# A change to a kernel

A Trainium2 kernel in raw Bass. Each change is traced through the code before it is run; then its result is given, and at the end why.

## The inputs

From the reference program:

~~~python
D_MODEL = 2048
BATCH = 1
SEQ = 256
DEPTH = 2
D_MIX = D_MODEL
HEAD_DIM = 128
N_HEADS_A = 8
N_HEADS_B = 8
D_A = N_HEADS_A * HEAD_DIM
D_B = N_HEADS_B * HEAD_DIM
IDX_HEADS = 16
IDX_DIM = 64
TOPK_MAX = 256
Q_BLOCK = 128
RET_CHUNK = 128
N_BUCKETS = 32
MAX_EXACT = 16
MAX_DISTANCE = 128
ROPE_BASE = 10000.0
EPS = 1e-6
IN_SIZES = (D_A, HEAD_DIM, HEAD_DIM, D_A, IDX_HEADS * IDX_DIM, IDX_DIM, IDX_HEADS, D_B, D_B, D_B, D_B)
N_IN = 2 * D_A + 2 * HEAD_DIM + IDX_HEADS * IDX_DIM + IDX_DIM + IDX_HEADS + 4 * D_B
DEPTH_2 = 1
PLE_DIM = 256
D_CONV = D_MODEL // 2
CONV_K = 3
D_REC = D_MODEL // 2
HG_HEAD_DIM = 128
HG_HEADS = D_REC // HG_HEAD_DIM
HG_VDIM = D_REC // HG_HEADS
CHUNK = 64
LB_FLOOR = 1e-30
IN_SPLITS = [D_CONV, D_CONV, D_CONV, D_CONV,
             D_REC, D_REC, D_REC, D_REC,
             D_MODEL, D_MODEL]
IN_COLS = sum(IN_SPLITS)
_drawn_inputs = setup_inputs
def setup_inputs(seed=0):
    out = dict(first_inputs(seed))
    for name, value in second_inputs(seed + 1).items():
        if name != "x":
            out[name + "_2"] = value
    return out
def setup_inputs(seed=0):
    import zlib
    import numpy as np
    out = dict(_drawn_inputs(seed))
    spreads = {}
    factors = {'q_norm_gain': 8.0,
     'k_norm_gain': 8.0,
     'ret_norm_gain': 4.968,
     'norm_mix_g_2': 4.236,
     'hg_norm_g_2': 64.0,
     'ple_norm_g_2': 64.0,
     'final_norm_g_2': 7.743,
     'p_2': 8.0,
     'w_ple_gate_2': 8.0,
     'w_ple_proj_2': 8.0}
    for name, (base, spread) in spreads.items():
        noise = np.random.default_rng([zlib.crc32(name.encode()), seed]).standard_normal(out[name].shape)
        drawn = base * np.exp(spread * noise) if base else spread * noise
        out[name] = __import__('jax').numpy.asarray(drawn.astype(out[name].dtype))
    for name, factor in factors.items():
        out[name] = (out[name] * factor).astype(out[name].dtype)
    return out
~~~

## The kernel

This version passes the check below. Parts that the changes do not touch are left out, as marked.

~~~python
from contextlib import ExitStack, contextmanager
import math
import numpy as np
import concourse.bass as bass
from concourse import mybir
F32 = mybir.dt.float32
F32R = mybir.dt.float32r
BF16 = mybir.dt.bfloat16
I32 = mybir.dt.int32
U8 = mybir.dt.uint8
ALU = mybir.AluOpType
ACT = mybir.ActivationFunctionType
AX = mybir.AxisListType.X
# ... lines 14 to 17 left out
M = S // P
KT = D // P
DEPTH = 2
HD = 128
# ... lines 22 to 29 left out
CH = 512
# ... lines 31 to 63 left out
NV2 = _at
LEVELS = 7
# ... lines 66 to 76 stand in the diff
MOD_AFTER = {2: 2, 6: 3, 9: 4, 12: 5, 16: 6, 20: 7}
LAYER = NCH + 1 + 4 + 4
# ... lines 79 to 104 left out
class Seen:
    def __init__(self, eng, sem, start=0):
        self.eng, self.sem, self.n, self.i, self.per, self.base = eng, sem, start, None, 0, 0
    def next(self, more=1):
        self.n += more
        return self.n + self.base if self.i is None else self.i * self.per + (self.base + self.n)
    def skip(self, n):
        self.n += n
    def ahead(self, n):
        v = self.next(n)
        self.n -= n
        return v
# ... lines 117 to 127 left out
def build(nc, x, c, positions, rel_bias, norm_gain, w_mod, b_mod, w_in, q_norm_gain, k_norm_gain, ret_norm_gain,
# ... lines 129 to 131 left out
    with ctx:
        def sb(name, shape, dt=F32):
            return ctx.enter_context(nc.sbuf_tensor(name, shape, dt))
        def sem(name):
            return ctx.enter_context(nc.semaphore(name))
# ... lines 137 to 139 left out
        proj = sb("proj", [P, M, 8192])
        raw = sb("raw", [P, RAW, 4, CH])
# ... lines 142 to 154 left out
        st = sb("st", [P, 64])
# ... lines 156 to 204 left out
        sq = scr[:, 5376:6016]
# ... lines 206 to 257 left out
        raw_landed = [sem(f"raw_landed{j}") for j in range(RAW)]
        hi_ready = sem("hi_ready")
        raw_read = sem("raw_read")
        mod_read = sem("mod_read")
        split_used = sem("split_used")
        acc_taken = sem("acc_taken")
# ... lines 264 to 273 left out
        gate_rows = sem("gate_rows")
# ... lines 275 to 291 left out
        keys_spread = sem("keys_spread")
        onehot_ready = sem("onehot_ready")
# ... lines 294 to 300 stand in the diff
        rstd_ready = sem("rstd_ready")
        turn_in = sem("turn_in")
# ... lines 303 to 308 left out
        k_turned = sem("k_turned")
        kt_ready = sem("kt_ready")
        qi_turned = sem("qi_turned")
        qit_ready = sem("qit_ready")
        dots_ready = sem("dots_ready")
# ... lines 314 to 395 left out
        wi = [ktiles(w_in[l]) for l in range(DEPTH)]
        wo = [ktiles(w_out[l]) for l in range(DEPTH)]
# ... lines 398 to 404 stand in the diff
        def two(j, col, n):
# ... lines 406 to 425 left out
        SUM_AT, TAKE_AT = {}, {}
        for l in range(DEPTH):
            for k in range(0 if l else FRONT, NCH + 5):
                for x, (n, q, slot) in PLAN[l][k][1].items():
                    if q == 7:
                        SUM_AT[n], TAKE_AT[n] = (l, k, 7), (l, k + 1, 3)
                        if 8 <= k < 11:
                            at = k if x == 1 else k + 1
# ... lines 434 to 439 stand in the diff
                            SUM_AT[n], TAKE_AT[n] = (l, k, 5), None
        SUMS, TAKES = ({v: n for n, v in d.items() if v} for d in (SUM_AT, TAKE_AT))
# ... lines 442 to 444 left out
        @block.sync
# ... lines 446 to 461 stand in the diff
                      .then_inc(raw_landed[slot], 16)
            def vector_rows(name, ap, done):
                o, k = V2[name]
                sp.dma_start(xn[o:o + k, 0, 0, :], ap.rearrange("l (k p) -> (l k) p", p=P)).then_inc(done, 16)
            sp.dma_start(kst[:, :], consts).then_inc(s_const, 16)
# ... lines 467 to 469 left out
            sp.dma_start(xres[:, :, :], x_rows).then_inc(s_x, 16)
            sp.dma_start(vcol[0:96, 0:P], b_mod.rearrange("l (k p) -> (l k) p", p=P)).then_inc(s_vec, 16)
            sp.dma_start(vcol[96:128, 0:P], norm_gain.rearrange("l (k p) -> (l k) p", p=P)).then_inc(s_vec, 16)
# ... lines 473 to 477 left out
            sp.dma_start(xn[o:o + k, 0, 0, :], conv_w_2[0].rearrange("t (k p) -> (t k) p", p=P)).then_inc(s_vec, 16)
            for j in range(2, RAW):
                mod_pair(0, j)
            def pieces(src, col, n, width=CH, kts=4):
                for j in range(RAW):
                    sp.wait_ge(raw_read, free.next(2))
                    sp.dma_start(raw[:, j, 0:kts, 0:width], src(j, col, width)).then_inc(raw_landed[j], 16)
            def land_pair(slot, src):
                sp.wait_ge(raw_read, free.next(2))
                sp.dma_start(raw[:, slot, :, :].rearrange("p (k a) n -> p k (a n)", a=2), src).then_inc(raw_landed[slot], 16)
# ... lines 488 to 500 stand in the diff
                    if l == 0 and k < FRONT:
                        continue
                    rows, mods = PLAN[l][k]
                    w, width = full(wi[l] if k <= NCH else wo[l]), TAIL if g == NCH else CH
                    for j in range(4):
                        if (l, k, j) == (0, FRONT, 0):
                            slot_free(4 * SLOTS)
                        land(rows[j], w(j, g * CH, width), width)
                        if 2 * j + 1 in mods:
                            n, q, slot = mods[2 * j + 1]
                            land_pair(slot, wm[n // 6][:, 2 * q:2 * q + 2, n % 6 * 2 * CH:(n % 6 + 1) * 2 * CH])
                if l == 0:
                    for j in range(RAW):
                        sp.wait_ge(raw_read, free.next(2))
                        sp.dma_start(raw[:, j, 0:2, :], wp2[:, :, j * CH:(j + 1) * CH]).then_inc(raw_landed[j], 16)
            sp.dma_start(lvm[:, :, :], levels).then_inc(s_levels, 16)
# ... lines 517 to 533 left out
        def _(pe):
# ... lines 535 to 559 left out
            def gemm(turns, halves, group, width=CH, side=None, side_per=None, at=None,
# ... lines 561 to 624 left out
            def chunk_halves(n):
                return [(h % SPL, (2 * h, 2 * h + 1)) for h in range(8)] * n
# ... lines 627 to 676 left out
            def look_up(n):
                if n % 4 == 0 and n >= 8:
                    pe.wait_ge(bias_ready, n // 4 - 1)
                pe.wait_ge(onehot_ready, n + 1)
                w = S if n < 16 else P
                for e in range(CH // w):
                    for m in range(w // P):
                        c = (n % 4 * (CH // w) + e) * KPG * NH + m * S
                        for b in range(3):
                            mm = pe.matmul(bias_cols(n)[:, c:c + KPG * NH], onehot[:, n % 4, e * w + m * P:e * w + (m + 1) * P],
# ... lines 687 to 693 stand in the diff
                for u in range(2):
                    c_col = v2("c", 2 * j + u).broadcast_to([P, 32])
                    for b in range(2):
                        g = 32 * (2 * b + u)
# ... lines 698 to 706 stand in the diff
                for j in range(4):
                    mm = pe.matmul(tps[:, 1, 2 * j:2 * j + 2], mrows[:, j * P:(j + 1) * P], picks, start=True, stop=True)
                mm.then_inc(mod_summed, 2)
            def turn_rows(k):
                pe.wait_ge(xs_ready, M * (k // 4 + 1))
                if k:
                    pe.wait_ge(xt_ready, k // 2)
                for e in range(2):
                    for m in range(M):
                        o = e * S + m * P
                        tr = pe.transpose(tps[:, 0, o:o + P], xs[:, m, (k + e) * P:(k + e + 1) * P], ident)
                tr.then_inc(xt_turned, 1)
            def quarter_half(i, g, h):
                if g == 0:
                    t_lo.skip(2)
                    pe.wait_ge(turn_lo, t_lo.ahead(2))
                pe.wait_ge(raw_read, lo.next())
                slot = (2 * FRONT * i + 2 * g + h) % SPL
                for u in range(2):
                    kt = 4 * i + 2 * h + u
                    for m in range(M):
                        hi_m, lo_m = (t[:, kt, m * P:(m + 1) * P] for t in (ht_hi, ht_lo))
                        o = acc[:, g, m, :] if g < 2 else sps[:, m, :]
                        pe.matmul(o, hi_m, w_hi[:, slot, u, :], start=kt == 0, stop=False)
                        pe.matmul(o, hi_m, w_lo[:, slot, u, :], start=False, stop=False)
                        mm = pe.matmul(o, lo_m, w_hi[:, slot, u, :], start=False, stop=kt == KT - 1)
                mm.then_inc(split_used, 1)
# ... lines 734 to 746 left out
            for j in range(24):
# ... lines 748 to 756 left out
                if j == 18:
                    pe.wait_ge(vec_ready, 2)
                    turn_rows(0)
                if j == 22:
                    turn_rows(2)
# ... lines 762 to 782 stand in the diff
            rq, rs, rt = (Seen(pe, s) for s in (rqt_ready, rst_ready, ret_taken))
            rd = Seen(pe, rot_done, 2)
            kr, gt = Seen(pe, k_ready), Seen(pe, gate_rows)
            def index_queries(g):
# ... lines 787 to 790 left out
                tr.then_inc(qi_turned, 1)
            def index_dots(b):
                for e in range(2):
# ... lines 794 to 796 left out
                    pe.matmul(sps[:, e, P:P + S], qt[r, b, P:S], kit[r, :], start=True,
                              stop=True).then_inc(dots_ready, 1)
            def index_start(t, x, first):
                if x == 12:
                    pe.wait_ge(acc_taken, taken.ahead(1))
# ... lines 802 to 804 left out
                    tr.then_inc(k_turned, 1)
# ... lines 806 to 815 left out
                        index_queries(k // 2 + 1)
            def gate_columns(l):
# ... lines 818 to 828 stand in the diff
                    tr.then_inc(k_turned, 1)
            def heads(t, x, first):
                if first and x == 0:
                    pe.wait_ge(kt_ready, ktt.next())
                    pe.wait_ge(mod_taken, m_taken.ahead(1))
# ... lines 834 to 840 stand in the diff
                    if x % 8 == 0:
                        pe.wait_ge(qn_ready, qn.next())
                        for m in range(M):
                            tr = pe.transpose(tps[:, b, m * P:(m + 1) * P], xn[:, b, m, :], ident)
                        tr.then_inc(qn_turned, 1)
                    if x % 8 == 2:
                        pe.wait_ge(qt_ready, qtr.next())
                        pe.wait_ge(y_ready, yr.next())
                        pe.matmul(sps[:, b, 0:P], qt[:, b, 0:P], ktile[:, 0:P], start=True, stop=True)
                        pe.matmul(sps[:, b, P:P + S], qt[:, b, P:S], ktile, start=True,
                                  stop=True).then_inc(scores_ready, 1)
                    if x % 8 == 5:
                        pe.wait_ge(probs_ready, prb.next())
                        for n in range(3):
                            tr = pe.transpose(tps[:, b, n * P:(n + 1) * P], lg[:, b, n * P:(n + 1) * P], ident)
                        tr.then_inc(probs_turned, 1)
                    if x % 8 == 7:
                        pe.wait_ge(pt_ready, ptr.next())
                        v = [proj[:, m, VA:VA + HD] for m in range(M)]
                        pe.matmul(sps[:, b, 0:P], pt[:, b, 0:P], v[0], start=True, stop=True)
                        pe.matmul(sps[:, b, P:S], pt[:, b, P:S], v[0], start=True, stop=False)
                        pe.matmul(sps[:, b, P:S], pt[:, b, S:S + P], v[1], start=False,
                                  stop=True).then_inc(heads_out, 1)
# ... lines 864 to 923 left out
            for l in range(DEPTH):
                if l:
                    pe.wait_ge(mod_taken, m_taken.ahead(1))
                    gemm(1, chunk_halves(2), 8, at=(l, 0), ready=layer_ready)
                if l:
                    gemm(1, chunk_halves(2), 8, at=(l, 2), side=index_start)
                else:
                    gemm(1, chunk_halves(1), 8, at=(l, 3), side=lambda t, x, first: index_start(t, x + 8, first))
                gemm(1, chunk_halves(2), 8, at=(l, 4), side=index)
                gemm(1, chunk_halves(2), 8, at=(l, 6), side=lambda t, x, first: gate_and_keys(l, x))
                gemm(1, chunk_halves(2), 8, at=(l, 8), side=heads)
                gemm(1, chunk_halves(2), 8, at=(l, 10), side=lambda t, x, first: heads(1 + l, x, False))
                gemm(1, chunk_halves(2), 8, at=(l, 12), side=lambda t, x, first: retention(l, x))
                gemm(1, chunk_halves(1), 8, at=(l, 14), width=TAIL, side=last_retention(l))
                if l == 0:
                    gemm(1, chunk_halves(2), 8, at=(l, 15), ready=early_ready,
                         side=late_side(output_columns, gated_outputs(l)))
                    gemm(1, chunk_halves(2), 8, at=(l, 17), side=embedding_turned)
                    pe.wait_ge(p_lo, 1)
                    gemm(1, [(j, (4, 5)) for j in range(4)], 1, reads=2, side=next_layer)
# ... lines 944 to 1064 left out
        def _(act):
# ... lines 1066 to 1075 left out
            slot_free = Seen(act, split_used)
# ... lines 1077 to 1079 left out
            def link(ins):
                ins.then_inc(act_link, 1)
                act.wait_ge(act_link, linked.next())
            linked = Seen(act, act_link)
            def split(turns, nh, group, width=CH, halves=2, evac=None, side=None, side_per=None, at=None,
                      prior=None, flush=True, turning=None, scales=None):
# ... lines 1086 to 1160 left out
            def row_square(m, g, at):
                act.activation(proj[:, m, at + g * CH:at + (g + 1) * CH], xres[:, m, g * CH:(g + 1) * CH], ACT.Square,
                               accum_out=st[:, 56 + 4 * m + g:57 + 4 * m + g]).then_inc(squares_ready, 1)
# ... lines 1164 to 1194 left out
            def turned_rows(k):
                act.wait_ge(xt_turned, k // 2 + 1)
                act.activation(xt(k, 2), tps[:, 0, :], ACT.Copy).then_inc(xt_ready, 1)
            def scaled_rows(i):
                if i == 0:
                    act.wait_ge(rstd_ready, 1)
                for m in range(M):
                    act.activation(xs[:, m, i * CH:(i + 1) * CH], xres[:, m, i * CH:(i + 1) * CH], ACT.Copy,
                                   scale=st[:, 22 + m:23 + m]).then_inc(xs_ready, 1)
            def tiles_high(k):
                act.wait_ge(tiles_formed, k // 2 + 1)
                act.activation(ht_hi[:, k:k + 2, :], xt(k, 2).rearrange("p (e t) -> p e t", e=2), ACT.Copy)\
                   .then_inc(turn_hi, 2)
# ... lines 1208 to 1216 left out
            turned_rows(0)
            bias_out(4)
            scaled_rows(1)
# ... lines 1220 to 1247 stand in the diff
            def embedding_tiles(t, x, first):
                if x == 15:
                    act.wait_ge(p_turned, 1)
                    act.activation(pt_hi, tps[:, 0, :].rearrange("p (k t) -> p k t", t=S), ACT.Copy).then_inc(p_hi, 1)
            def embedding_out(t, x, first):
                if first and x in (0, 1):
                    for c in (2 * x, 2 * x + 1):
                        if c == 0:
                            act.wait_ge(rstd_ready, 4)
                        act.activation(xl[:, 0, c * CH:(c + 1) * CH], xres[:, 0, c * CH:(c + 1) * CH], ACT.Copy,
                                       scale=st[:, 22:23]).then_inc(rows_scaled[0], 1)
                if first and x in (-1, 0, 1, 4):
                    g = (-1, 0, 1, 4).index(x)
                    act.wait_ge(split_used, from_embedding[0] + g + 1)
                    act.activation(emb[:, :, g * CH:(g + 1) * CH], acc[:, (from_embedding[1] + g) % 2, :, :], ACT.Copy)\
                       .then_inc(acc_taken, 1)
            gtu, grd, gout = Seen(act, gate_turned), Seen(act, gate_rows), Seen(act, gate_out)
            def scaled_by_row(o, b, func):
                for m in range(M):
                    r = act.activation(o[:, m, :], acc[:, b, m, :], func, scale=st[:, 22 + m:23 + m])
                r.then_inc(acc_taken, 1)
# ... lines 1269 to 1283 left out
            for l in range(DEPTH):
                first_acc = 2 + LAYER * l
                def index_keys(t, x, first):
# ... lines 1287 to 1293 left out
                    if x == 15:
                        act.wait_ge(k_turned, ktn.next())
                        act.activation(kit, tps[:, 0, 0:S], ACT.Copy).then_inc(kt_ready, 1)
                def index_relu():
                    for e in range(2):
                        act.wait_ge(dots_ready, dr.next())
                        act.activation(sps[:, e, 0:384], sps[:, e, 0:384], ACT.Relu).then_inc(relu_ready, 1)
                def index_queries():
                    act.wait_ge(qi_turned, qtn.next())
# ... lines 1303 to 1308 left out
                def gate_columns():
                    act.wait_ge(gate_turned, gtu.next())
                    act.activation(ttmp[0:KT, P:2 * P], tps[0:KT, 0, 0:P], ACT.Copy).then_inc(gate_rows, 1)
# ... lines 1312 to 1325 stand in the diff
                    if x == 9:
# ... lines 1327 to 1334 stand in the diff
                    for b in range(2):
                        act.wait_ge(probs_turned, pbt.next())
                        act.activation(pt[:, b, :], tps[:, b, 0:384], ACT.Copy).then_inc(pt_ready, 1)
                def heads(t, x, first):
                    n = x % 8
# ... lines 1340 to 1346 stand in the diff
                        for b in range(2):
                            act.wait_ge(qn_turned, qnt.next())
                            act.activation(qt[:, b, :], tps[:, b, 0:S], ACT.Copy, scale=v2("q_norm_gain", l))\
                               .then_inc(qt_ready, 1)
                    if n == 7:
                        for b in range(2):
                            act.wait_ge(max_ready, mx.next())
                            act.activation(lg[:, b, 0:P], lg[:, b, 0:P], ACT.Exp, bias=st[:, 44 + 2 * b:45 + 2 * b],
                                           accum_out=st[:, 48 + 2 * b:49 + 2 * b])
                            act.activation(lg[:, b, P:384], lg[:, b, P:384], ACT.Exp, bias=st[:, 45 + 2 * b:46 + 2 * b],
                                           accum_out=st[:, 49 + 2 * b:50 + 2 * b]).then_inc(probs_ready, 1)
# ... lines 1358 to 1378 left out
                up8, up10 = (to_proj(base=a * CH) for a in (8, 10))
                def up12(g, b):
# ... lines 1381 to 1383 left out
                    act.activation(proj[:, :, 12 * CH + g * CH + cut:12 * CH + (g + 1) * CH], acc[:, b, :, cut:CH],
                                   ACT.Silu).then_inc(acc_taken, 1)
# ... lines 1386 to 1389 left out
                else:
                    act.wait_ge(split_used, SPL + 6 * FRONT + 2)
                    down6(0, 0)
                def front_end(t, x, first):
                    if x == 1:
                        act.wait_ge(split_used, SPL + 6 * FRONT + 4)
                        down6(1, 1)
                    index_keys(t, x + 8, first)
                def third(g, b):
                    act.activation(proj[:, :, 4 * CH:5 * CH], sps[:, :, :], ACT.Copy).then_inc(acc_taken, 1)
                if l:
                    split(1, 16, 8, evac=down4, at=(l, 2), side=index_keys, prior=(down6, 1), flush=False)
                else:
                    split(1, 8, 8, evac=to_proj(base=3 * CH), at=(l, 3), side=front_end, prior=(third, 0), flush=False)
                split(1, 16, 8, evac=down2, at=(l, 4), side=index, prior=(down4, 1), flush=False)
                split(1, 16, 8, evac=ends, at=(l, 6), side=norms, prior=(down2, 1), flush=False)
                if l:
                    act.wait_ge(emb_out, 16)
                split(1, 16, 8, evac=up8, at=(l, 8), side=heads, prior=(ends, 1), flush=False)
                split(1, 16, 8, evac=up10, at=(l, 10), side=lambda t, x, first: heads(1 + l, x, False), prior=(up8, 1),
                      flush=False)
                def first_retention(t, x, first):
                    if x == 1:
                        probs_columns()
                    retention(x)
                split(1, 16, 8, evac=up12, at=(l, 12), side=first_retention,
                      prior=(up10, 1), flush=False)
# ... lines 1417 to 1487 left out
            prior = None
# ... lines 1489 to 1491 left out
            for col, n in W2_PARTS:
# ... lines 1493 to 1496 left out
                if col == GATES:
                    split(n // 2, 16, 8, evac=evac, side=hgrn, side_per={s: 2 for s in (hgt, hgf, hgd1, hgd2, hga, hgo)},
                          prior=prior, flush=False)
                else:
                    split(n // 2, 16, 8, evac=evac, side=first_columns if col == REC else None, prior=prior, flush=False)
                prior = evac, n - 1
# ... lines 1503 to 1532 left out
            for pair, side in zip(CONV_PAIRS, (hgrn_end, None, conv_first, conv_second)):
                evac = conv_evac(pair)
                split(1, 16, 8, evac=evac, side=side, prior=prior, flush=False)
                prior = evac, 1
# ... lines 1537 to 1546 left out
            def end_square(m, g):
                act.activation(proj[:, m, g * CH:(g + 1) * CH], xres[:, m, g * CH:(g + 1) * CH], ACT.Square, scale=D ** -0.5,
                               accum_out=end_sums[:, m, g:g + 1]).then_inc(end_squares, 1)
# ... lines 1550 to 1581 left out
        def _(dve):
# ... lines 1583 to 1591 left out
            def link(ins):
                ins.then_inc(dve_link, 1)
                dve.wait_ge(dve_link, linked.next())
# ... lines 1595 to 1598 left out
            def split(turns, nh, group, width=CH, halves=2, evac=None, side=None, side_per=None, at=None,
# ... lines 1600 to 1606 left out
                def body(t, first):
                    for x in range(nh):
# ... lines 1609 to 1630 left out
                        if at and x % 8 in mods:
                            n, q, slot = mods[x % 8]
# ... lines 1633 to 1714 left out
            m_land = [Seen(dve, s) for s in raw_landed]
# ... lines 1716 to 1737 left out
            root, accs = Seen(dve, root_ready), Seen(dve, acc_taken, 2)
# ... lines 1739 to 1780 left out
            def columns(i):
                at = slice(4 * i, 4 * i + 4)
                dve.wait_ge(mod_summed, m_sum.next(2))
                dve.tensor_tensor(modc_pairs[:, :, at], tps[:, 1, 0:8].rearrange("p (k a) -> p a k", a=2), b_pairs[:, :, at],
                                  ALU.add).then_inc(mod_taken, 2)
                dve.wait_ge(mod_taken, 1 + 2 * (i + 1))
                dve.scalar_tensor_tensor(acol[:, at], modc[:, KT + 4 * i:KT + 4 * i + 4], 1.0,
                                         v1("norm_gain", 4 * i, 4), ALU.add, ALU.mult).then_inc(columns_ready, 1)
            def rows_out(i):
                dve.wait_ge(mod_summed, m_free.next(2))
                dve.wait_ge(mod_read, 8 * (i + 1))
                dve.tensor_copy(mrows, tps[:, 1, :]).then_inc(mod_ready, 1)
            def tiles_low(k):
                dve.wait_ge(turn_hi, t_hi.next(2))
                t_lo.skip(2)
# ... lines 1796 to 1802 stand in the diff
                if j >= 4:
                    dve.wait_ge(onehot_used, j - 3)
                dve.tensor_scalar(onehot[:, j % 4, :], key_cols(j), kst[:, C_NB:C_NB + 1], 0.0, ALU.add, ALU.is_equal)\
# ... lines 1806 to 1811 left out
            def form(k):
                dve.wait_ge(xt_ready, k // 2 + 1)
                for e in range(2):
                    scale, bias_col = of_layer(0)(k + e)
# ... lines 1816 to 1822 stand in the diff
                                  ALU.subtract).then_inc(raw_read, 1)
                own.skip(1)
            for i in range(4):
                rows_out(i)
                columns(i)
# ... lines 1828 to 1838 stand in the diff
            du, rsr, rtk, rrt = Seen(dve, dots_used, 1), Seen(dve, rs_ready), Seen(dve, ret_taken, 2), Seen(dve, ret_root)
            gar, mbr = Seen(dve, ga_ready), Seen(dve, idx_causal)
# ... lines 1841 to 1843 left out
            def gains_of_layer(l):
                dve.wait_ge(mod_taken, mtk.next(12))
                dve.scalar_tensor_tensor(acol[:, l * KT:(l + 1) * KT], modc[:, l * 48 + KT:l * 48 + 2 * KT], 1.0,
                                         v1("norm_gain", l * KT, KT), ALU.add, ALU.mult).then_inc(scale_ready, 1)
# ... lines 1848 to 1860 left out
            for l in range(DEPTH):
# ... lines 1862 to 1866 left out
                def index_sum(k):
                    for e in range(2):
                        dve.wait_ge(relu_ready, rl.next())
                        dve.wait_ge(dots_used, du.next())
                        for m in range(M):
                            o = slice(0, P) if m == 0 else slice(P, 384)
                            w = WI + 2 * k + e
                            r = dve.scalar_tensor_tensor(idx[:, o], sps[:, e, o], proj[:, m, w:w + 1], idx[:, o],
                                                         ALU.mult, ALU.add)
                        r.then_inc(dots_used, 1)
                def index(t, x, first):
                    if x == 4:
# ... lines 1879 to 1894 stand in the diff
                                   st[:, 24:42].rearrange("p (m h) -> p m h", m=M)[:, :, a:z]).then_inc(rstd_ready, 1)
                tiles = [idx[:, 0:P], idx[:, P:384]]
                def norms_and_selection(t, x, first):
                    if x == 0 or x == 2:
                        index_sum(6 + x // 2)
                    if x == 2:
# ... lines 1901 to 1908 stand in the diff
                    if 5 <= x < 5 + TOPK // 8:
                        for m in range(M):
                            r = dve.max(tmp8[:, m, :], tiles[m])
                        link(r)
                        for m in range(M):
                            r = dve.match_replace(tiles[m], tmp8[:, m, :], tiles[m], -3.4e38)
                        link(r)
# ... lines 1916 to 1923 stand in the diff
                    for b in range(2):
                        dve.wait_ge(probs_ready, prb.next())
                        link(dve.reciprocal(st[:, 52 + 2 * b:54 + 2 * b], st[:, 48 + 2 * b:50 + 2 * b]))
                        dve.wait_ge(heads_out, ho.next())
                        for m in range(M):
                            g = proj[:, m, ds(col + b * HD, HD)]
# ... lines 1930 to 1932 left out
                def heads(t, x, first):
                    if x % 8 == 3 and not (first and x < 8):
                        outputs(t * (-4 * HD) + (GA + (4 if x > 8 else 10) * HD))
                    if x % 8 == 6:
                        for b in range(2):
                            dve.wait_ge(scores_ready, sc.next())
                            dve.wait_ge(lb_ready, lbr.next())
                            link(dve.scalar_tensor_tensor(lg[:, b, :], sps[:, b, 0:384], SCALE, lb_s[:, b, :],
                                                          ALU.mult, ALU.add))
                            dve.tensor_reduce(st[:, 44 + 2 * b:45 + 2 * b], lg[:, b, 0:P], AX, ALU.max, negate=True)\
                               .then_inc(logits_ready, 1)
                            dve.tensor_reduce(st[:, 45 + 2 * b:46 + 2 * b], lg[:, b, P:384], AX, ALU.max, negate=True)\
                               .then_inc(max_ready, 1)
# ... lines 1946 to 2053 left out
            prior = (gated_rows, 3, 8)
# ... lines 2055 to 2123 left out
            for col, n in W2_PARTS:
# ... lines 2125 to 2130 left out
                else:
                    split(n // 2, 16, 8, side=first_columns if col == REC else None, prior=prior)
                    prior = None
# ... lines 2134 to 2186 left out
            def merge(g, b):
                e = g % 2
                gt = proj[:, :, ds(6144 - e * 2048 + (g - e) * (CH // 2), CH)]
# ... lines 2190 to 2206 left out
            def gate_columns(t, x, first):
                early_tiles(x, None, True, gains("ple_norm_g_2"))
                row_steps(x)
                if x == 13:
                    weighted(0)
# ... lines 2212 to 2237 left out
            def link(ins):
                ins.then_inc(pool_link, 1)
                pool.wait_ge(pool_link, linked.next())
# ... lines 2241 to 2394 left out
~~~

## The check

Each version is built for the chip and then run in the instruction-level simulator with its race detector on. The run must end, and the outputs must be finite and agree with the reference within bounds. A version can fail by a data race, a semaphore race, a deadlock, NaN or inf, wrong values, a read of memory that it has not written, or a refusal by the build. The simulator fills memory that was never written with NaN and refuses most reads of bytes that still belong to an earlier tile.

## Change 1, to the kernel above

~~~diff
--- before.py
+++ after.py
@@ -66,11 +66,13 @@
 KPG = P // NB
 CHUNKS = [6, 5, 4, 3, 2, 1, 0, 7, 8, 9, 10, 11, 12, 13]
 FULL = (1, 3, 5, 7)
-PIECES = [{3: FULL, 4: FULL, 5: FULL, 6: FULL, 7: (5, 7), 8: (1, 3, 7), 9: FULL, 10: FULL, 11: (1, 3, 5),
-           12: (5, 7), 13: (3, 7), 15: (1, 3), 16: FULL, 17: FULL, 18: (1, 3)},
+PIECES = [{3: FULL, 4: FULL, 5: FULL, 6: (1, 3, 5), 7: (1,), 8: FULL, 9: FULL, 10: FULL, 11: FULL, 12: (5, 7), 13: (3, 7),
+           15: (1, 3), 16: FULL, 17: FULL, 18: (1, 3)},
           {1: (3, 7), 2: (1, 3, 7), 3: (1, 3, 7), 4: (1, 5), 5: (1, 5), 6: (1, 3), 8: (1, 3)}]
 FRONT = 3
 SLOTS = 8 + FRONT
+MOD_AT = (0, 2, 3, 5, 6, 7, 9, 10)
+W_AT = (1, 4, 8)
 RAW = 4
 SPL = 4
 TURNS = {p + 1: p for p in range(8)}
@@ -294,7 +296,6 @@
         onehot_used = sem("onehot_used")
         bias_ready = sem("bias_ready")
         rot_ready = sem("rot_ready")
-        sums_ready = sem("sums_ready")
         squares_ready = sem("squares_ready")
         row_summed = sem("row_summed")
         root_ready = sem("root_ready")
@@ -398,7 +399,14 @@
         wi2 = ktiles(w_in_2[0])
         wa2, wb2, wo2 = ktiles(w_a_out_2[0]), ktiles(w_b_out_2[0]), ktiles(w_o_2[0])
         wg2, wp2 = ktiles(w_ple_gate_2[0]), ktiles(w_ple_proj_2[0])
+        def mod_t(i, j):
+            return SLOTS * (i - 1) + 8 + MOD_AT[j] if i else j
+        def w_t(i, g):
+            return SLOTS * i + 8 + W_AT[g] if i < 3 else SLOTS * 3 + 8 + g
+        first_slots = {**{mod_t(i, j): (True, 8 * i + j + 1) for i in range(4) for j in range(8)},
+                       **{w_t(i, g): (False, 8 + 2 * (FRONT * i + g + 1)) for i in range(4) for g in range(FRONT)}}
         def landed_start(t):
+            return sum(32 if first_slots[j][0] else 16 for j in range(t % RAW, t + 1, RAW))
             return sum(32 if j % SLOTS < 8 else 16 for j in range(t % RAW, t + 1, RAW))
         def full(w):
             return lambda j, col, n: w[:, 4 * j:4 * j + 4, ds(col, n)]
@@ -434,6 +442,8 @@
                             SUM_AT[n], TAKE_AT[n] = (l, at, 1), (l, at, 5)
                         if k == 11:
                             SUM_AT[n], TAKE_AT[n] = (l, k + 1, 2), (l, k + 1, 6)
+                        if (l, k) == (0, 7):
+                            SUM_AT[n], TAKE_AT[n] = (l, k, 4), (l, k + 1, 0)
                         if k == 13:
                             SUM_AT[n], TAKE_AT[n] = (l, k + 2, 7), (l, k + 3, 3)
                         if k == 18:
@@ -446,16 +456,15 @@
         def _(sp):
             free = Seen(sp, raw_read)
             def slot_free(t):
-                i, j = divmod(t - RAW, SLOTS)
-                if t < RAW:
-                    return
-                if j < 8:
-                    sp.wait_ge(mod_read, 8 * i + j + 1)
-                else:
-                    sp.wait_ge(raw_read, 8 + 2 * FRONT * i + 2 * (j - 7))
+                if t >= RAW:
+                    modulation, count = first_slots[t - RAW]
+                    if modulation:
+                        sp.wait_ge(mod_read, count)
+                    else:
+                        sp.wait_ge(raw_read, count)
             def mod_pair(i, j):
-                slot = (SLOTS * i + j) % RAW
-                slot_free(SLOTS * i + j)
+                slot = mod_t(i, j) % RAW
+                slot_free(mod_t(i, j))
                 for b in range(2):
                     sp.dma_start(raw[:, slot, :, :].rearrange("p (k a) n -> p k a n", a=2)[:, :, b, :],
                                  wm[0][:, 2 * j:2 * j + 2, b * D + i * CH:b * D + (i + 1) * CH])\
@@ -488,13 +497,25 @@
             def land(slot, src, width=CH):
                 sp.wait_ge(raw_read, free.next(2))
                 sp.dma_start(raw[:, slot, :, 0:width], src).then_inc(raw_landed[slot], 16)
-            for i in range(4):
-                for j in range(0 if i else RAW, 8):
-                    mod_pair(i, j)
-                for g in range(FRONT):
-                    slot_free(SLOTS * i + 8 + g)
-                    slot = (SLOTS * i + 8 + g) % RAW
-                    sp.dma_start(raw[:, slot, :, :], full(wi[0])(i, CHUNKS[g] * CH, CH)).then_inc(raw_landed[slot], 16)
+            def first_weights(i, g):
+                slot = w_t(i, g) % RAW
+                slot_free(w_t(i, g))
+                sp.dma_start(raw[:, slot, :, :], full(wi[0])(i, CHUNKS[g] * CH, CH)).then_inc(raw_landed[slot], 16)
+            for j in range(RAW, 8):
+                mod_pair(0, j)
+            for i in range(3):
+                mod_pair(i + 1, 0)
+                first_weights(i, 0)
+                mod_pair(i + 1, 1)
+                mod_pair(i + 1, 2)
+                first_weights(i, 1)
+                for j in range(3, 6):
+                    mod_pair(i + 1, j)
+                first_weights(i, 2)
+                mod_pair(i + 1, 6)
+                mod_pair(i + 1, 7)
+            for g in range(FRONT):
+                first_weights(3, g)
             free.skip(8 * FRONT)
             for l in range(DEPTH):
                 for k, g in enumerate(CHUNKS + [NCH] + [0, 1, 2, 3]):
@@ -687,7 +708,7 @@
                                            rb_parts[:, b, :], start=b == 0, stop=b == 2)
                 mm.then_inc(onehot_used, 1)
             def mod_slot(i, j):
-                t = SLOTS * i + j
+                t = mod_t(i, j)
                 if j == 0:
                     pe.wait_ge(mod_taken, 1 + 2 * i)
                 pe.wait_ge(raw_landed[t % RAW], landed_start(t))
@@ -698,9 +719,8 @@
                         mm = pe.matmul(tps[g:g + 32, 1, :], c_col, raw[:, t % RAW, 2 * u + b, :], start=j == 0, stop=j == 7)
                 mm.then_inc(mod_read, 1)
             def mod_slots(i, first, count):
-                if i < 4:
-                    for j in range(first, first + count):
-                        mod_slot(i, j)
+                for j in range(first, first + count):
+                    mod_slot(i, j)
             def pair_sums():
                 m_taken.skip(2)
                 pe.wait_ge(mod_ready, m_ready.next())
@@ -762,21 +782,27 @@
             pe.wait_ge(acc_taken, taken.next(2))
             taken.skip(1)
             pair_sums()
-            for i in range(4):
-                for q in range(2 * FRONT):
-                    if i == 0 and q == 4:
-                        pe.wait_ge(bias_ready, 6)
-                    quarter_half(i, q // 2, q % 2)
-                    if i < 3 and q < 5:
-                        if q == 2 or q == 3:
-                            mod_slots(i + 1, 2 * q - 3, 1)
-                            turn_rows(4 * (i + 1) + 2 * (q - 2))
-                            mod_slots(i + 1, 2 * q - 2, 1)
-                        if q == 1:
-                            mod_slots(i + 1, 0, 1)
-                        if q == 4:
-                            mod_slots(i + 1, 5, 3)
-                            pair_sums()
+            for i in range(3):
+                mod_slots(i + 1, 0, 1)
+                quarter_half(i, 0, 0)
+                mod_slots(i + 1, 1, 2)
+                quarter_half(i, 0, 1)
+                turn_rows(4 * (i + 1))
+                quarter_half(i, 1, 0)
+                mod_slots(i + 1, 3, 2)
+                turn_rows(4 * (i + 1) + 2)
+                mod_slots(i + 1, 5, 1)
+                quarter_half(i, 1, 1)
+                mod_slots(i + 1, 6, 1)
+                if i == 0:
+                    pe.wait_ge(bias_ready, 6)
+                quarter_half(i, 2, 0)
+                mod_slots(i + 1, 7, 1)
+                pair_sums()
+                quarter_half(i, 2, 1)
+            for g in range(FRONT):
+                for h in range(2):
+                    quarter_half(3, g, h)
             ktt, dots = Seen(pe, kt_ready), Seen(pe, dots_used, 0)
             qit = Seen(pe, qit_ready)
             qn, qtr, prb, ptr, yr = (Seen(pe, s) for s in (qn_ready, qt_ready, probs_ready, pt_ready, y_ready))
@@ -818,11 +844,7 @@
                 pe.wait_ge(mod_taken, 1 + 12 * (l + 1))
                 pe.transpose(tps[0:KT, 0, 0:P], modc[:, l * 48 + 32:l * 48 + 48], ident).then_inc(gate_turned, 1)
             def gate_and_keys(l, x):
-                if x == 9 and l == 0:
-                    gate_columns(l)
                 if x == 10:
-                    if l == 0:
-                        pe.wait_ge(gate_rows, gt.next())
                     pe.wait_ge(k_ready, kr.next())
                     for m in range(M):
                         tr = pe.transpose(tps[:, 0, S + m * P:S + (m + 1) * P], xn[:, 1, m, :], ident)
@@ -834,7 +856,7 @@
                 if x % 8 == 5:
                     pe.wait_ge(mod_taken, m_taken.ahead(1))
                 if t == 2 and x == 3:
-                    gate_columns(1)
+                    gate_columns(l)
                 if t == 2 and x == 5:
                     pe.wait_ge(gate_rows, gt.next())
                 for b in range(2):
@@ -1220,28 +1242,26 @@
             turned_rows(2)
             bias_out(5)
             for i in range(4):
+                tiles_high(4 * i)
+                tiles_high(4 * i + 2)
                 for g in range(FRONT):
-                    t = SLOTS * i + 8 + g
+                    t = w_t(i, g)
                     for h in range(2):
                         if h == 0:
                             act.wait_ge(raw_landed[t % RAW], landed_start(t))
                         act.wait_ge(split_used, slot_free.next())
                         act.activation(w_hi[:, (2 * FRONT * i + 2 * g + h) % SPL, :, :], raw[:, t % RAW, 2 * h:2 * h + 2, :],
                                        ACT.Copy).then_inc(hi_ready, 1)
-                    if g == 0:
-                        tiles_high(4 * i)
-                        tiles_high(4 * i + 2)
+                    if i < 3 and g < 2:
+                        turned_rows(4 * (i + 1) + 2 * g)
                 if i < 2:
                     scaled_rows(i + 2)
-                if i < 3:
-                    turned_rows(4 * (i + 1))
-                    turned_rows(4 * (i + 1) + 2)
                 if i == 3:
                     act.wait_ge(lb_stats, 1)
                     act.activation(lb_t[:, 1, :], lb_t[:, 0, :], ACT.Exp).then_inc(lb_exp, 1)
             results.skip(8 * FRONT - 8)
             groups[0] += FRONT
-            rr, ktn, qtn, dr = (Seen(act, s) for s in (sums_ready, k_turned, qi_turned, dots_ready))
+            ktn, qtn, dr = (Seen(act, s) for s in (k_turned, qi_turned, dots_ready))
             qnt, mx, pbt = Seen(act, qn_turned, 2), Seen(act, max_ready), Seen(act, probs_turned)
             rqt_t, rout, rvar = Seen(act, rqk_turned), Seen(act, ret_out), Seen(act, ret_var)
             from_embedding = [0, 0]
@@ -1312,14 +1332,19 @@
                 def gates_out(l):
                     act.wait_ge(gate_rows, grd.next())
                     act.dma_start(gates[l * KT:(l + 1) * KT, :], ttmp[0:KT, P:2 * P]).then_inc(gate_out, 16)
+                def squares(a, z):
+                    act.wait_ge(acc_taken, first_acc + (6 if a else 7))
+                    for m in range(M):
+                        for h in range(a, z):
+                            r = act.activation(sq[:, (h - a) * HD:(h - a + 1) * HD], proj[:, m, h * HD:(h + 1) * HD], ACT.Square,
+                                               accum_out=st[:, 4 + 9 * m + h:5 + 9 * m + h])
+                        link(r)
                 def norms(t, x, first):
                     if x == 0 or x == 2:
                         index_relu()
-                    if x == 13 and l == 0:
-                        gate_columns()
                     if x == 4 or x == 13:
                         a, z = (4, 9) if x == 4 else (0, 4)
-                        act.wait_ge(sums_ready, rr.next())
+                        squares(a, z)
                         act.activation(st[:, 24:42].rearrange("p (m h) -> p m h", m=M)[:, :, a:z],
                                        st[:, 4:22].rearrange("p (m h) -> p m h", m=M)[:, :, a:z],
                                        ACT.Sqrt, bias=eps, scale=1.0 / HD).then_inc(root_ready, 1)
@@ -1327,8 +1352,6 @@
                         act.wait_ge(acc_taken, first_acc + 5)
                         act.activation(proj[:, :, GA:GA + DA], proj[:, :, GA:GA + DA], ACT.Silu).then_inc(ga_ready, 1)
                     if x == 14:
-                        if l == 0:
-                            gates_out(l)
                         act.wait_ge(k_turned, ktn.next())
                         act.activation(ktile, tps[:, 0, S:2 * S], ACT.Copy, scale=v2("k_norm_gain", l)).then_inc(kt_ready, 1)
                 def probs_columns():
@@ -1340,7 +1363,7 @@
                     if t == 2 and x == 7:
                         gate_columns()
                     if t == 2 and x == 8:
-                        gates_out(1)
+                        gates_out(l)
                     if n == 1 and not (first and x < 8):
                         probs_columns()
                     if n == 4:
@@ -1796,7 +1819,7 @@
                 dve.tensor_tensor(ht_lo[:, k:k + 2, :], xt(k, 2).rearrange("p (e t) -> p e t", e=2),
                                   ht_hi[:, k:k + 2, :].bitcast(F32), ALU.subtract).then_inc(turn_lo, 2)
             for t in range(4 * SLOTS):
-                m_land[t % RAW].skip(32 if t % SLOTS < 8 else 16)
+                m_land[t % RAW].skip(32 if first_slots[t][0] else 16)
             buckets()
             for j in range(24):
                 dve.wait_ge(keys_spread, j + 1)
@@ -1816,7 +1839,7 @@
                     r = dve.tensor_scalar(xt(k + e), xt(k + e), scale, bias_col, ALU.mult, ALU.add)
                 r.then_inc(tiles_formed, 1)
             def low_halves(i, g, h):
-                t = (SLOTS * i + 8 + g) % RAW
+                t = w_t(i, g) % RAW
                 slot = (2 * FRONT * i + 2 * g + h) % SPL
                 dve.wait_ge(hi_ready, hi.next())
                 dve.tensor_tensor(w_lo[:, slot, :, :], raw[:, t, 2 * h:2 * h + 2, :], w_hi[:, slot, :, :].bitcast(F32),
@@ -1828,11 +1851,11 @@
                 dve.wait_ge(columns_ready, i + 1)
                 form(4 * i)
                 form(4 * i + 2)
+                tiles_low(4 * i)
+                tiles_low(4 * i + 2)
                 for g in range(FRONT):
                     for h in range(2):
                         low_halves(i, g, h)
-                        if g == 0:
-                            tiles_low(4 * i + 2 * h)
             results.skip(8 * FRONT)
             groups[0] += FRONT
             rl, sc, lbr, prb, ho = (Seen(dve, s) for s in (relu_ready, scores_ready, lb_ready, probs_ready, heads_out))
@@ -1879,16 +1902,6 @@
                         dve.wait_ge(acc_taken, accs.next(3))
                     if x >= 4 and x % 2 == 0:
                         index_sum(x // 2 - 2)
-                def squares(a, z):
-                    for m in range(M):
-                        w = sq[:, 0:(z - a) * HD]
-                        h = proj[:, m, a * HD:z * HD]
-                        link(dve.tensor_tensor(w, h, h, ALU.mult))
-                        r = dve.tensor_reduce(st[:, 4 + 9 * m + a:4 + 9 * m + z], w.rearrange("p (h d) -> p h d", d=HD),
-                                              AX, ALU.add)
-                        if m == 0:
-                            link(r)
-                    r.then_inc(sums_ready, 1)
                 def scales(a, z):
                     dve.wait_ge(root_ready, root.next())
                     dve.reciprocal(st[:, 4:22].rearrange("p (m h) -> p m h", m=M)[:, :, a:z],
@@ -1901,8 +1914,7 @@
                         dve.wait_ge(dots_used, du.ahead(1))
                         dve.sem_inc(idx_ready, 1)
                     if x == 4:
-                        dve.wait_ge(acc_taken, accs.next(3))
-                        squares(4, 9)
+                        accs.skip(3)
                     if x == 5:
                         scales(4, 9)
                         dve.wait_ge(idx_causal, mbr.next(2))
@@ -1916,8 +1928,7 @@
                     if x == 4 + TOPK // 8:
                         dve.tensor_scalar(mb, idx, -3.2e38, -1e30, ALU.is_ge, ALU.mult).then_inc(sel_ready, 1)
                     if x == 13:
-                        dve.wait_ge(acc_taken, accs.next())
-                        squares(0, 4)
+                        accs.skip(1)
                     if x == 14:
                         scales(0, 4)
                 def outputs(col):
~~~

### Trace

**Step 1. The hunks, in order.**
- `PIECES[0]` is redistributed; `MOD_AT` and `W_AT` are added.
- Semaphore `sums_ready` goes.
- `mod_t`, `w_t` and `first_slots` number the 44 early fills of `raw`. `landed_start` reads that table.
- `SUM_AT`/`TAKE_AT` get a case for (0,7).
- SP: `slot_free`, `mod_pair` and the early DMA order change.
- PE: `mod_slot`, `mod_slots` and the early loop change (`tps` 0/1, `acc`, `sps`). The l == 0 `gate_columns` and its `gate_rows` wait leave `gate_and_keys`. In `heads`, `gate_columns(1)` becomes `gate_columns(l)`.
- ACT: early loop order changes; `squares` moves here (`sq`, `st` 4:22). `gate_columns`/`gates_out` leave `norms`, and `gates_out(1)` becomes `gates_out(l)`.
- DVE: skips, slot number and `tiles_low` order change; `squares` is removed, with two `accs.next` turned into skips.

**Step 2. Fill numbering.** For i = 0, `mod_t(1,j)` is 8,10,11,13,14,15,17,18 and `w_t(0,g)` is 9,12,16. Together these fill 8..18. The middle trip gives 19..29, the next 30..40, and `w_t(3,g)` gives 41,42,43. With 0..7 in front, all 44 keys exist once. SP issues 8,9,10,11,12,13,14,15,16,17,18, in increasing order. For t = 9, `landed_start` sums fills 1, 5, 9: 32+32+16 = 80, which is what lands on `raw_landed[1]`. The closing `slot_free(44)` looks up 40 = `mod_t(3,7)`, giving `mod_read >= 32`. That is PE's last early modulation read.

**Step 3. Can the early loop lock up?** Fill 13 needs fill 9, that is `raw_read >= 10`, after both halves of w(0,0). Fill 16 needs w(0,1), `raw_read >= 12`. ACT reaches w(0,1) only after `turned_rows(4)`, which waits for `xt_turned >= 3`. PE issues `turn_rows(4)` after `quarter_half(0,0,1)`, needing only fills 8 to 11 and w(0,0). So fill 16 proceeds. `turn_rows(6)` needs `xt_ready >= 3`, given by `turned_rows(4)`, and fills 13 and 14, which SP issues before 16. ACT's `turned_rows(6)` then gets `xt_turned >= 4`. Its halves 4 and 5 need matmul halves 0 and 1, already issued.

`mod_slots(1,7,1)` follows half 4. DVE's `rows_out(1)` follows half 5 and needs `mod_read >= 16`; half 5 needs no later PE work. `pair_sums` gets `mod_ready`, and `columns(1)` lifts `mod_taken` to 5, which `mod_slot(2,0)` awaits. Middle trip i = 1 repeats the pattern with fills 19..29. At i = 2, `turn_rows(12)` needs `xs_ready >= 8`, given by `scaled_rows(3)` after ACT's i = 1. No cycle appears.

**Step 4. Is `xt` rewritten too early?** ACT now writes `xt(4,2)` before w(0,1) and w(0,2). Its `xt_turned` increment comes from PE after `quarter_half(0,0,1)`, which waited on `turn_lo` for both pairs. Those increments follow `tiles_low`'s reads. Even a shared address is ordered through that chain. For `tps[:, 0, :]`, `pe.wait_ge(xt_ready, k // 2)` guards the bank.

**Step 5. Are all modulation pieces still scheduled?** New counts are 4,4,4,3,1,4,4,4,4,2,2,2,4,4,2 = 48, as before. Group ends fall at (4,7), (7,1), (9,7), (11,7), (16,3), (18,3). The second gets SUM (0,7,4) and TAKE (0,8,0), before the next piece at (8,1). The third gets (0,10,1)/(0,10,5). The hidden bodies of `PLAN` and the side steps are left out, so nothing more can be claimed there.

**Step 6. Squares on ACT.** Operands are SBUF, and `accum_out` columns 4+9m+h match the read `st[:,4:22]`. `sq` has 640 columns, and five heads use 640. The waits are `first_acc + 6` = 8 and `first_acc + 7` = 9 for l = 0, equal to the values DVE waited for. Could ACT wait on its own later increment? Previously ACT's x == 4 waited on DVE, which itself waited on 8, so ACT had already issued that increment; the same holds for 9. `link(r)` makes the sums of each m complete before `Sqrt`. DVE's reciprocal still follows `root_ready`. The skipped waits total 4, keeping `accs` aligned. `sums_ready` has no printed user left.

**Step 7. Who now makes layer 0's gates?** The removed PE lines were `if x == 9 and l == 0: gate_columns(l)`. The remaining call is under `if t == 2 and x == 3:`. The calls of PE `heads` are `side=heads` on `gemm(1, ...)` at (l,8), one turn, and `heads(1 + l, x, False)` at (l,10). For l = 0 the second gives t = 1; for l = 1 it gives t = 2. With one turn the first gives t = 0. So `t == 2` is met only in layer 1, and `gate_columns(l)` there is `gate_columns(1)`, the same as before.

ACT is built alike: `if t == 2 and x == 7: gate_columns()` and `if t == 2 and x == 8: gates_out(l)`, called with `heads(1 + l, x, False)`. Its removed lines were x == 13 and x == 14 with l == 0.

Thus in layer 0 nothing printed increments `gate_turned` or `gate_rows`, and `act.dma_start(gates[0:KT, :], ...)` with `gate_out` += 16 is never issued. Counts within the trio agree in layer 1, since each `Seen` starts at 0 and takes its first value there.

**Step 8. What consumes them?** `gout = Seen(act, gate_out)` is declared for ACT, and layer 0 has `gated_outputs(l)` and the output chunks at (l,15). The consuming lines are left out. In the passing version `gate_out` reached 16 in layer 0 and 32 in layer 1. A consumer of layer 0's rows of `gates` in DRAM must wait for the first 16. That increment now can come only from ACT's `heads` in layer 1. Layer 1 depends on layer 0's gated output through `next_layer`, and ACT's queue is in order, so its own wait would never be met. The same holds for a wait placed on SP or another engine, since layer 1 needs the result. Were no wait present, the read would touch unwritten DRAM.

**Step 9. Weighing.** The early refill schedule and moved squares close; their riskiest access is ACT's early `xt` write, closed by `turn_lo` ahead of `turn_rows`. The missing layer 0 gates do not close and hold on every schedule. The expected first symptom is a stall on `gate_out` before layer 0's output is finished. An unwritten-memory report or NaN is the lesser possibility, if the hidden consumer does not wait.

Verdict before the run: it deadlocks (chance of passing: 6 in 100).

### Result

The version deadlocked.

~~~text
DeadlockException: Deadlock detected!
simulate(): machine quiescent with 38 timeline(s) still parked — deadlock:
  core 0 I-11046: parked on SemWait { wait: SyncWait { sync_type: semaphore, id: 128, ant_name: Some("gate_out"), wait_mode: sem_ge_imm, wait_value: Some(16), wait_reg: None }, receive_overhead_ns: 4 }
  core 0 I-13946: parked on SemWait { wait: SyncWait { sync_type: semaphore, id: 112, ant_name: Some("hi_ready"), wait_mode: sem_ge_imm, wait_value: Some(126), wait_reg: None }, receive_overhead_ns: 7 }
  core 0 I-16239: parked on SemWait { wait: SyncWait { sync_type: semaphore, id: 116, ant_name: Some("acc_taken"), wait_mode: sem_ge_imm, wait_value: Some(28), wait_reg: None }, receive_overhead_ns: 8 }
  core 0 I-367: parked on SemWait { wait: SyncWait { sync_type: semaphore, id: 113, ant_name: Some("raw_read"), wait_mode: sem_ge_imm, wait_value: Some(210), wait_reg: None }, receive_overhead_ns: 0 }
[cut]
~~~

## Trying a fix

Steps 7 and 8 found this fault: the wait for `gate_out` at 16 stays parked because layer 0 calls `heads` only with `t` 0 and 1, under tests for `t == 2`. The guards can follow the layer; the old place cannot serve, as `TAKE_AT` is now (0, 8, 0).

~~~diff
--- before.py
+++ after.py
@@ -856,7 +856,7 @@
                 if x % 8 == 5:
                     pe.wait_ge(mod_taken, m_taken.ahead(1))
-                if t == 2 and x == 3:
+                if t == 1 + l and x == 3:
                     gate_columns(l)
-                if t == 2 and x == 5:
+                if t == 1 + l and x == 5:
                     pe.wait_ge(gate_rows, gt.next())
                 for b in range(2):
@@ -1361,7 +1361,7 @@
                 def heads(t, x, first):
                     n = x % 8
-                    if t == 2 and x == 7:
+                    if t == 1 + l and x == 7:
                         gate_columns()
-                    if t == 2 and x == 8:
+                    if t == 1 + l and x == 8:
                         gates_out(l)
                     if n == 1 and not (first and x < 8):
~~~

Both layers now run the trio once, in the turn at `(l, 10)`. Layer 0 needs `mod_taken` 13, whose take at (0, 8, 0) is earlier, and `gate_out` reaches 16 there. The transpose uses `tps[:, 0]` after the `qt_ready` wait, and `gate_rows` precedes the next transposes, as in layer 1. The risk is a left-out use of `ttmp` or a wait for `gate_out` before that turn; layer 1's identical placement makes it small. Chance of passing: 86 in 100.

The patched version passed the check.

The run confirms that moving the four guards to `t == 1 + l` lets layer 0's gates be stored before they are waited for; the patched version was not run on a chip. The patch cures the fault and gives up no part of the change. The forecast's low risk for `ttmp` rested on left-out lines, and the pass bears it out in the simulator. The printed code shows no other place to mend.

## Why change 1 failed

The rule that decides the case comes from the code and the message: a wait ends only if the increments that it counts can be reached without that wait having ended first. Before the change, layer 0 had its own transpose, copy and store behind `l == 0`, so the guard on layer 1's turn in `heads` did no harm. A chip would hang too, since the Trainium skill's page "Debugging Trainium Hangs" lists an unsatisfiable set of semaphore waits as a cause; not run.

The trace in hindsight. The forecast of a deadlock was right. Step 7 decided it by working out t for both `heads` calls in both layers. Step 8 named the semaphore and the count. Its account of the consumer rested on left-out lines, and its placing of the wait was a guess. The result settles that a wait exists, so its unwritten-DRAM alternative falls away. Step 5 left the body of `PLAN` open; the patched version keeps the same pieces and early order, and its pass supports them in the simulator.

To carry over. When one layer's special branch is deleted in favour of a shared callback, evaluate the callback's guard with the arguments actually passed in each layer, on every engine, and confirm that the increment each layer waits for is still reached.
